# A change to a kernel

A Trainium2 kernel in raw Bass. Each change is traced through the code before it is run; then its result is given, and at the end why.

## The inputs

From the reference program:

~~~python
D_MODEL = 1024
BATCH = 1
SEQ = 1024
DEPTH = 1
DEC_BATCH = 1
DEC_SEQ = 64
PAST_LEN = 256
CHUNK = 64
MIX_WIDTH = D_MODEL
RWKV_WIDTH = MIX_WIDTH // 2
RWKV_HEAD = 64
RWKV_HEADS = RWKV_WIDTH // RWKV_HEAD
DECAY_LORA = 32
AAA_LORA = 32
GATE_LORA = 64
GLA_WIDTH = MIX_WIDTH - RWKV_WIDTH
GLA_HEADS = 4
GLA_DV = GLA_WIDTH // GLA_HEADS
GLA_DK = GLA_DV // 2
GLA_KEY_WIDTH = GLA_HEADS * GLA_DK
GLA_GATE_RANK = 16
GLA_TAU = 16.0
RWKV_PROJ = 3 * RWKV_WIDTH + DECAY_LORA + AAA_LORA + GATE_LORA
GLA_PROJ = 2 * GLA_KEY_WIDTH + GLA_WIDTH + GLA_GATE_RANK + GLA_WIDTH
IN_PROJ = RWKV_PROJ + GLA_PROJ
N_GROUPS = 4
EXPERTS_PER_GROUP = 4
N_EXPERTS = N_GROUPS * EXPERTS_PER_GROUP
TOP_K = 2
D_EXPERT = 512
RMS_EPS = 1e-6
LNX_EPS = 64e-5
kernel_name = "rwkv7_gla_hier_moe_streaming_step"
~~~

The reference program's inputs, by name, type and shape:

~~~text
x_prompt: float32 [1, 1024, 1024]
x_sample: float32 [1, 64, 1024]
c_prompt: float32 [1, 1024]
c_sample: float32 [1, 1024]
state_rwkv_shift: float32 [1, 1, 1664]
state_rwkv_wkv: float32 [1, 1, 8, 64, 64]
state_gla_kv: float32 [1, 1, 4, 64, 128]
w_ada: float32 [1, 1024, 6144]
b_ada: float32 [1, 6144]
norm1_g: float32 [1, 1024]
norm2_g: float32 [1, 1024]
w_in: float32 [1, 1024, 3216]
mu_shift: float32 [1, 1664]
w0: float32 [1, 512]
w_decay_up: float32 [1, 32, 512]
a0: float32 [1, 512]
w_a_up: float32 [1, 32, 512]
w_g_up: float32 [1, 64, 512]
k_k: float32 [1, 512]
k_a: float32 [1, 512]
r_k: float32 [1, 8, 64]
lnx_w: float32 [1, 512]
lnx_b: float32 [1, 512]
w_gla_gate_up: float32 [1, 16, 256]
b_gla_gate: float32 [1, 256]
gla_norm_g: float32 [1, 512]
w_out: float32 [1, 1024, 1024]
w_router_group: float32 [1, 1024, 4]
b_router_group: float32 [1, 4]
w_router_expert: float32 [1, 1024, 16]
b_router_expert: float32 [1, 16]
w_expert_gate: float32 [1, 16, 1024, 512]
w_expert_up: float32 [1, 16, 1024, 512]
w_expert_down: float32 [1, 16, 512, 1024]
w_ada_final: float32 [1024, 2048]
b_ada_final: float32 [2048]
normf_g: float32 [1024]
~~~

## The kernel

This version passes the check below. Parts that the changes do not touch are left out, as marked.

~~~python
from contextlib import ExitStack
import concourse.bass as bass
from concourse import mybir
F32 = mybir.dt.float32
I32 = mybir.dt.int32
U32 = mybir.dt.uint32
ALU = mybir.AluOpType
ACT = mybir.ActivationFunctionType
AX_X = mybir.AxisListType.X
P = 128
D = 1024
KT = D // P
# ... lines 13 to 18 left out
NJ = RW // P
# ... lines 20 to 23 left out
DE = 512
# ... lines 25 to 41 left out
NBO = max((2 * T - sum(S_MAIN + tail_of(p) for p in range(k)) + k * (S_OVER - 1)) // S_OVER for k in range(2, NE + 1))
NBO += -NBO % 8
NPASS = NBO // 2
NTILE = T_OVER + NPASS
RMS_EPS, LNX_EPS = 1e-6, 64e-5
DECAY_SCALE = -0.6065306597126334
F_A, F_B, F_K, F_R, F_V, F_WG, F_BG = [NJ * i for i in range(7)]
# ... lines 49 to 54 stand in the diff
for _name, _n in (("mu", 13), ("w0", 4), ("a0", 4), ("kk", 4), ("ka", 4), ("rk", 4), ("lw", 4), ("lb", 4),
                  ("bg", 2), ("gn", 4), ("n1", 8), ("sh", 13)):
    PC[_name] = _rows
    _rows += _n
NPAR = _rows
def build(nc, a, o, debug=None):
    ctx = ExitStack()
    with ctx:
# ... lines 63 to 68 left out
        d = {
            "scores": dram("block_scores", (2, 16, 4 * DIAG)),
            "inverse": dram("block_inverse", (2, 64, 256)),
            "mod": dram("mod_rows", (2, 8 * D)),
            "feat": dram("feature_major", (F_TILES * P, T)),
            "x1": dram("x_after_mixer", (T, D)),
            "h2": dram("moe_input", (T, D)),
            "y": dram("expert_rows", (NTILE * P, D)),
        }
        banks = ctx.enter_context(nc.psum_tensor("banks", [P, 8 * 512], F32))
        psum = [banks[:, 512 * i:512 * i + 512] for i in range(8)]
        c = {
            "ident": sb("ident", [P, P]), "ones": sb("ones", [P, P]), "headones": sb("headones", [P, P]),
            "after": sb("after", [P, P]),
# ... lines 83 to 87 left out
            "cT": sb("cT", [P, KT, 32]),
# ... lines 89 to 103 left out
        with nc.sbuf_tensor("feats0", [P, F_TILES, P], F32) as feats0:
# ... lines 105 to 110 left out
        with nc.sbuf_tensor("final_rows", [P, 2, 3, D], F32) as final_rows:
# ... lines 112 to 120 left out
def substitution(pool, U, N, V, part, strict, ident, m, then, last):
    G_ = pool
    then(G_.tensor_tensor(N[0:m], U[0:m], strict[0:m], ALU.mult))
    then(G_.tensor_tensor(V[0:m], N[0:m], ident[0:m], ALU.add))
    for r in range(14, 0, -1):
        shape = [m, r, 15 - r]
        to = part[0:m, 0:r * (15 - r)].rearrange("p (s t) -> p s t", s=r)
        rows = V[0:m, 0:r, r + 1:16]
        then(G_.tensor_tensor(to, N[0:m, 0:r, r:r + 1].to_broadcast(shape), V[0:m, r:r + 1, r + 1:16].to_broadcast(shape), ALU.mult))
        add = G_.tensor_tensor(rows, rows, to, ALU.add)
# ... lines 131 to 133 left out
def keep_running(pe, bank, ident, count):
    for _ in range(count):
        pe.matmul(bank[:, 0:P], ident[:, :], ident[:, :], start=True, stop=True)
def over4(mask):
    return mask.unsqueeze(1).to_broadcast([mask.shape[0], 4, mask.shape[1]])
def need(eng, sem, value):
    if not isinstance(value, int) or value > 0:
        eng.wait_ge(sem, value)
def reg(eng, value):
    return value if isinstance(value, int) else eng.to_reg(value)
def modulation_block(nc, a, d, c, psum):
    with nc.cleanup_on_exit(), ExitStack() as ctx:
# ... lines 146 to 152 left out
        cs = sb("cs", [2, D])
        ce = sb("ce", [2, D])
        cT = c["cT"]
        prow = sb("prow", [P, P])
        xin = sb("xin", [P, NT, D])
        sq = sb("sq", [P, D])
# ... lines 159 to 182 left out
        mod_done = sem("mod_done")
# ... lines 184 to 218 left out
        def _(pool):
            nc.gpsimd.memset(cT[:, :, :], 0.0).then_inc(cT_zeroed, 1)
# ... lines 221 to 230 left out
            nc.gpsimd.affine_select(out=c["ident"][:, :], in_=c["ones"][:, :], pattern=[[1, P]], compare_op=ALU.is_equal,
# ... lines 232 to 243 left out
            for g in range(2):
                for q in range(4):
                    pool.dma_start(brow[32 * q:32 * q + 32, g, :], a["b_ada"][:, 1024 * g + 256 * q:1024 * g + 256 * q + 256].to_broadcast([32, 256])).then_inc(b_loaded, 16)
# ... lines 247 to 254 left out
        def _(pe):
            pe.wait_ge(ident_made, 1)
            pe.wait_ge(c_step, 4)
            for k in range(KT):
                mm = pe.transpose(psum[6][:, 2 * k:2 * k + 2], cs[:, k * P:(k + 1) * P], c["ident"][0:2, 0:2])
            mm.then_inc(c_turned, 1)
            pe.wait_ge(cT_ready, 1)
            def x_tile(n):
                m = rows_of(n)
                pe.wait_ge(xn_ready, n + 1)
                for h in range(2):
                    need(pe, x_read[h], n - 1)
                    for q in range(4):
                        mm = pe.transpose(x_b[n % 2][h][:, q * P:q * P + m], xin[0:m, n, (4 * h + q) * P:(4 * h + q + 1) * P],
                                          c["ident"][0:m, 0:m])
                    mm.then_inc(x_turned[h], 1)
            def mod_group(g):
                for q in range(KT):
                    if q % 4 == 0:
                        pe.wait_ge(w_loaded[g][q // 4], 16)
                    for r in range(4):
                        mm = pe.matmul(mod_b[g][32 * r:32 * r + 32, 0:256], cT[:, q, :], W[:, g, q, 256 * r:256 * r + 256],
                                       start=q == 0, stop=q == KT - 1)
                mm.then_inc(mod_done, 1)
            def turn_row(g):
                pe.wait_ge(row_ready, g + 1)
                for h in range(2):
                    mm = pe.transpose(row_b[g][:, P * h:P * h + P], modrow[:, g, P * h:P * h + P], c["ident"][:, :])
# ... lines 283 to 286 left out
            pe.transpose(psum[7][:, 0:NPAR], prow[0:NPAR, :], c["ident"][0:NPAR, 0:NPAR]).then_inc(p_turned, 1)
# ... lines 288 to 293 left out
        def _(act):
# ... lines 295 to 302 left out
            def rstd_of(n):
# ... lines 304 to 308 left out
                nc.scalar.activation(rstd[0:m, n:n + 1], ss[0:m, n:n + 1], ACT.Ln, scale=1.0 / D, bias=eps[0:m, :]).then_inc(log_ready, 1)
# ... lines 310 to 327 left out
        def _(dve):
# ... lines 329 to 332 left out
            nc.vector.tensor_copy(cT[:, :, 0:2], psum[6][:, 0:2 * KT].rearrange("p (k b) -> p k b", b=2)).then_inc(cT_ready, 1)
# ... lines 334 to 355 left out
            for half in range(2):
                q = slice(64 * half, 64 * half + 64)
                nc.vector.tensor_copy(c["ident64"][q, :], c["ident"][q, q]).then_inc(mask_step, 1)
# ... lines 359 to 361 left out
            for half in range(2):
                q = slice(64 * half, 64 * half + 64)
                nc.vector.tensor_tensor(c["level"][q, :, :], c["level"][q, :, :], c["after"][q, q].unsqueeze(1).to_broadcast([64, 2, 64]), ALU.mult).then_inc(mask_step, 1)
            dve.wait_ge(mask_step, 13)
            dve.wait_ge(b_loaded, 128)
            for g in range(2):
                dve.wait_ge(mod_done, g + 1)
# ... lines 369 to 376 left out
def projection_block(nc, a, d, c, banks):
    with nc.cleanup_on_exit(), ExitStack() as ctx:
        sems = {}
        def sg(name):
            if name not in sems:
                sems[name] = nc.alloc_semaphore(name=name)
            return sems[name]
# ... lines 384 to 390 left out
        w_mod = c["feats0"][:, 0:32, :].rearrange("p (k r) n -> p k (r n)", k=KT)
        b_mod = sb("b_mod", [P, P])
        mod = sb("mod", [P, P])
# ... lines 394 to 416 left out
        w_fin = a["w_ada_final"].rearrange("(k p) n -> p k n", p=P)
        b_fin = a["b_ada_final"].rearrange("(l n) -> l n", l=1)
        feat = d["feat"]
        q0, k0, v0, r0 = RP, RP + GK, RP + 2 * GK, RP + 2 * GK + GV
        g0 = r0 + GR
        GLA = {"dg": ("k", 5, r0),
               "q0": ("r", 5, q0), "k0": ("v", 6, k0), "va0": ("k", 6, v0), "vb0": ("r", 6, v0 + P), "ga0": ("v", 7, g0), "gb0": ("k", 7, g0 + P),
               "va1": ("r", 7, v0 + 2 * P), "q1": ("v", 8, q0 + P), "k1": ("k", 8, k0 + P), "ga1": ("r", 8, g0 + 2 * P), "gb1": ("v", 9, g0 + 3 * P),
               "vb1": ("k", 9, v0 + 3 * P)}
        block = ctx.enter_context(nc.Block())
# ... lines 427 to 437 stand in the diff
        def of_row(buf, i, rows=slice(0, P), at=0):
            if i == 0:
                return buf[rows, at:at + 704].rearrange("p (c t) -> p c t", c=2)
            return buf[rows, at + 704:at + T]
        def tiles(ap):
            return ap[:, X1].rearrange("p (n t) -> p n t", t=P)
# ... lines 444 to 446 left out
        def _(sp):
            def w_load(n, at, m=P):
                sp.dma_start(W[n][:, :, 0:m], w_in[:, :, bass.ds(at, m)]).then_inc(sg("w_loaded_" + n), 16)
            def gla_load(name):
                slot, use, at = GLA[name]
                sp.wait_ge(sg(slot + "_done"), use - 1)
# ... lines 453 to 461 stand in the diff
                need(sp, sg("g_done"), j)
                for lo, hi, name in ((0, 32, "w_decay_up"), (32, 64, "w_a_up"), (64, 128, "w_g_up")):
                    sp.dma_start(up[lo:hi, :], a[name][0][:, bass.ds(j * P, P)]).then_inc(sg("up_loaded"), 16)
            sp.sem_inc(sg("w_loaded_v"), 16)
            w_load("k", RW)
            w_load("r", 0)
# ... lines 468 to 474 left out
            for j in range(NJ):
                mod_load(j, 0)
# ... lines 477 to 481 left out
                else:
                    gla_load("dg")
                    gla_load("q0")
                mod_load(j, 1)
                if j < NJ - 1:
                    sp.wait_ge(sg("v_done"), j + 2)
# ... lines 488 to 496 stand in the diff
                sp.wait_ge(sg("made_" + n), ready)
                sp.dma_start(feat[row * P:row * P + P, :], out[n][:, :]).then_inc(sg(f"last_{n}_stored"), 16)
# ... lines 499 to 505 stand in the diff
            fetch(0, F_QD)
            store("K", F_KI + 1, NJ + 2)
            store("W", F_SG + 2, NJ + 2)
            for n in "AR":
                sp.wait_ge(sg("stored_" + n), 16 * (NJ + 2))
            for n in "BK":
# ... lines 512 to 522 left out
        def _(pool):
# ... lines 524 to 542 left out
            pool.wait_ge(sg("masks16"), 4)
            nc.gpsimd.tensor_tensor(part16[:, 16:24], part16[:, 0:8], part16[:, 8:16], ALU.mult).then_inc(sg("masks16"), 1)
            pool.wait_ge(sg("masks16"), 5)
            nc.gpsimd.tensor_tensor(c["quarter"][:, :], part16[:, 16:20], part16[:, 20:24], ALU.add).then_inc(sg("masks16"), 1)
            pool.wait_ge(sg("masks16"), 6)
            def store(n, row, src, ready):
                need(pool, sg("made_" + n), ready)
# ... lines 550 to 561 stand in the diff
                mod_store(j, 0)
                mod_store(j, 1)
                need(pool, sg("v_mixed"), 2 * j + 2)
                pool.dma_start(feat[bass.ds((F_V + j) * P, P), :], mix["v"][:, :]).then_inc(sg("stored_V"), 16)
                for n, f in (("W", F_WG), ("G", F_BG), ("A", F_A), ("B", F_B), ("K", F_K), ("R", F_R)):
                    store(n, f + j, out[n], j + 1)
            for j in range(NJ):
                features(j)
            mod_store(NJ - 1, 2)
# ... lines 571 to 581 left out
            for u in range(2):
                pool.dma_start(d["inverse"][u], V16[64 * u:64 * u + 64, :, :].rearrange("p s t -> p (s t)")).then_inc(sg("first_V16_out"), 16)
            store("K", F_KI, out["K"], NJ + 1)
            store("A", F_GV, out["A"], NJ + 1)
            store("B", F_GV + 1, out["B"], NJ + 1)
            store("W", F_SG, out["W"], NJ + 1)
            store("A", F_GV + 2, out["A"], NJ + 2)
# ... lines 589 to 595 stand in the diff
            return banks[0:rows, 512 * (first + i):512 * (first + i) + hi - lo]
        @block.tensor
        def _(pe):
            def project(dst, w):
                for i, (lo, hi) in enumerate(CHUNKS):
                    for q in range(KT):
                        mm = pe.matmul(out_of(dst, i), w[:, q, :], hT[:, q, lo:hi], start=q == 0, stop=q == KT - 1)
                return mm
            def raise_rank(dst, lo_row, hi_row, src):
                for i, (lo, hi) in enumerate(CHUNKS):
                    mm = pe.matmul(out_of(dst, i), up[lo_row:hi_row, :], src[lo_row:hi_row, lo:hi], start=True, stop=True)
                return mm
            def head_sums(dst, src):
                for i, (lo, hi) in enumerate(CHUNKS):
                    mm = pe.matmul(out_of(dst, i), c["headones"][:, :], src[:, lo:hi], start=True, stop=True)
                return mm
# ... lines 612 to 619 stand in the diff
                                       start=q == 0, stop=q == KT - 1)
                if ks[-1] == KT - 1:
                    mm.then_inc(sg("ada_done"), 1)
            def raise_two(src):
                for i, (lo, hi) in enumerate(CHUNKS):
                    w_mm = pe.matmul(out_of(A, i), up[0:32, :], src[0:32, lo:hi], start=True, stop=True)
                    a_mm = pe.matmul(out_of(B, i), up[32:64, :], src[32:64, lo:hi], start=True, stop=True)
# ... lines 627 to 641 left out
                for u in range(2):
                    for v in range(1 + u):
                        at = slice(64 * v, 64 * v + 64) if u else slice(SEQ, T)
                        mm = pe.matmul(banks[64 * v:64 * v + 64, 7 * 512 + 64 * (2 * u + g):7 * 512 + 64 * (2 * u + g) + 64],
                                       out["B"][q, at], out["A"][q, at], start=True, stop=True)
                mm.then_inc(sg("diagonal_done"), 1)
            def features(j):
# ... lines 649 to 656 stand in the diff
                project(B, W["r"]).then_inc(sg("r_done"), 1)
                if j:
                    diagonal(j - 1, 0)
                mod_turn(j, 0, range(0, KT // 2))
                need(pe, sg("k_read"), 2 * j + 2)
                need(pe, sg("r_read"), 2 * j + 2)
                pe.wait_ge(sg("lora_made"), 3)
# ... lines 664 to 667 left out
                mod_turn(j, 0, range(KT // 2, KT))
# ... lines 669 to 674 left out
                mod_turn(j, 1)
# ... lines 676 to 703 left out
            mod_turn(NJ - 1, 2)
# ... lines 705 to 840 left out
        def _(dve):
# ... lines 842 to 857 left out
            def centre(i):
# ... lines 859 to 862 left out
                need(dve, sg("mid_taken"), 2 * i + 2)
                nc.vector.tensor_tensor(tiles(b), tiles(b), mid[:, 0:NP].unsqueeze(2).to_broadcast([P, NP, P]), ALU.subtract).then_inc(sg("b_centred"), 1)
                nc.vector.tensor_scalar(b[:, X2], b[:, X2], mid[:, NP:NT], None, ALU.subtract).then_inc(sg("b_centred"), 1)
                need(dve, sg("b_centred"), 2 * i + 2)
            def ends(dst, i, at):
                need(dve, sg("ep_made"), i + 1)
                d2 = dst[:, at, :].rearrange("p a n -> p (a n)")
# ... lines 870 to 878 stand in the diff
            dve.wait_ge(sg("lora_made"), 3)
            def features(j):
                dve.wait_ge(sg("k_read"), 2 * j + 2)
                dve.wait_ge(sg("k_before"), j + 1)
                need(dve, sg("k_squared"), j)
# ... lines 884 to 891 stand in the diff
                dve.wait_ge(sg("w_read"), j + 1)
                nc.vector.tensor_scalar(sig_w[:, :], sig_w[:, :], DECAY_SCALE, None, ALU.mult).then_inc(sg("ld_made"), 1)
                dve.wait_ge(sg("ld_made"), j + 1)
                need(dve, sg("em_made"), j)
                nc.vector.tensor_tensor_scan(b[:, :], reset[:, :], sig_w[:, :], 0.0, ALU.mult, ALU.add).then_inc(sg("b_summed"), 1)
                mod_add(j, 0)
                centre(j)
# ... lines 899 to 911 left out
                mod_add(j, 1)
# ... lines 913 to 979 left out
            mod_add(NJ - 1, 2)
# ... lines 981 to 984 left out
def recurrence_block(nc, a, o, d, c, psum):
    with nc.cleanup_on_exit(), ExitStack() as ctx:
        sems = {}
        def sg(name):
            if name not in sems:
                sems[name] = nc.alloc_semaphore(name=name)
            return sems[name]
        def sb(name, shape, dt=F32):
            return ctx.enter_context(nc.sbuf_tensor("mixer_" + name, shape, dt))
        ident, ones, headones = c["ident"], c["ones"], c["headones"]
# ... lines 995 to 1013 left out
        w_out = sb("w_out", [P, KT, D])
        wr = sb("wr", [P, KT, NG + NE])
        rbias = sb("rbias", [P, NG + NE])
        rows = sb("rows", [P, 3, D])
        rows_s = sb("rows_s", [P, 3, 512])
        HALF = ((slice(0, DEC), slice(0, 512)), (slice(DEC, P), slice(512, D)))
        x, x1, h2 = [sb(n, [P, D]) for n in ("x", "x1", "h2")]
# ... lines 1021 to 1056 left out
        def feats_of(n):
            return (f"feats{n % 2}_loaded", 32 * ((n + 1) // 2) + 16 * (1 - n % 2))
        def gates_of(n):
            return (f"gates{n % 2}_loaded", 32 * ((n + 1) // 2))
        @block.sync
        def _(sp):
# ... lines 1063 to 1074 left out
            def load_feats(n):
# ... lines 1076 to 1078 left out
                for lo, hi in ((0, 20), (28, 36)):
                    sp.dma_start(feats[u][:, lo:hi, :], feat[:, lo:hi, cols]).then_inc(sg(f"feats{u}_loaded"), 16)
            def load_gates(n):
# ... lines 1082 to 1084 left out
                for lo, hi in ((20, 28), (36, 40)):
                    sp.dma_start(feats[u][:, lo:hi, :], feat[:, lo:hi, cols]).then_inc(sg(f"gates{u}_loaded"), 16)
# ... lines 1087 to 1090 left out
            def store_inverse(n):
                w(sp, "V16_made", n - 1)
                w(sp, f"blocks{n % 2}_loaded", 16 * (n // 2))
                sp.dma_start(d["inverse"][n % 2], V16[:, :, :].rearrange("p s t -> p (s t)")).then_inc(sg("V16_out"), 16)
            def load_blocks(n, m):
# ... lines 1096 to 1098 left out
                sp.dma_start(blocks[0:m, n % 2], of_tile[0:m]).then_inc(sg(f"blocks{n % 2}_loaded"), 16)
# ... lines 1100 to 1110 left out
            def row(i, at):
                sp.dma_start(rows[:, i, :], d["mod"][0:1, at * D:(at + 1) * D].to_broadcast([P, D])).then_inc(sg("rows_loaded"), 16)
                for q, cols in HALF:
                    sp.dma_start(rows_s[q, i, :], d["mod"][1:2, at * D + cols.start:at * D + cols.stop].to_broadcast([DEC, 512])).then_inc(sg("rows_loaded"), 16)
# ... lines 1115 to 1117 left out
            def second_loads():
# ... lines 1119 to 1122 left out
                sp.dma_start(rbias[:, 0:NG], a["b_router_group"].to_broadcast([P, NG])).then_inc(sg("router_loaded"), 16)
                sp.dma_start(rbias[:, NG:], a["b_router_expert"].to_broadcast([P, NE])).then_inc(sg("router_loaded"), 16)
                part_of_w_out(0)
                part_of_w_out(1)
            def third_loads():
                part_of_w_out(2)
                part_of_w_out(3)
                sp.dma_start(h2[:, :], a["norm2_g"].to_broadcast([P, D])).then_inc(sg("rows_loaded"), 16)
                for q, cols in HALF:
                    sp.dma_start(x1[q, 0:512], a["norm2_g"][:, cols].to_broadcast([DEC, 512])).then_inc(sg("rows_loaded"), 16)
# ... lines 1133 to 1177 left out
        def _(pe):
            def turn(bank, src, m, n1, name):
                for j in range(src.shape[1]):
                    mm = pe.transpose(bank[0:m, j * P:(j + 1) * P], src[:, j, 0:m], ident[:, :])
# ... lines 1182 to 1200 left out
            def back(n0, n):
# ... lines 1202 to 1233 left out
                def ht(half):
                    def run():
# ... lines 1236 to 1243 left out
                        for q in range(4):
                            mm = pe.transpose(b_[:, q * P:(q + 1) * P], h2[:, (4 * half + q) * P:(4 * half + q + 1) * P], ident[:, :])
# ... lines 1246 to 1270 left out
                def ht_sample():
                    w(pe, "ATT1_read", n + 1)
                    w(pe, "h2_made", n0)
                    for q in range(4):
                        mm = pe.transpose(psum[7][:, q * P:q * P + P], h2[:, q * P:q * P + P], ident[:, :])
# ... lines 1276 to 1482 left out
            def turn_state(i):
                pe.wait_ge(sg("S_made"), (1, NT)[i])
                pe.wait_ge(sg("SA_read"), (1, NT)[i])
                for j in range(NJ):
                    mm = pe.transpose(psum[6][0:64, j * P:(j + 1) * P], S[:, j, :], ident[:, :])
                mm.then_inc(sg("S_turned"), 1)
            def turn_first_state():
                pe.wait_ge(sg("state_loaded"), 48)
                pe.wait_ge(sg("TGV_read"), 1)
                for j in range(NJ):
                    mm = pe.transpose(psum[7][:, j * 64:(j + 1) * 64], state_in[0:64, j * P:(j + 1) * P], ident[0:64, 0:64])
# ... lines 1494 to 1533 left out
        def _(act):
# ... lines 1535 to 1542 left out
            def back(n0, m):
# ... lines 1544 to 1552 left out
                def norm():
# ... lines 1554 to 1557 left out
                    rsqrt(st[0:m, 1:2], st[0:m, 0:1], 1.0 / D, 1, m, "x1_log", "x1_rstd", n0)
# ... lines 1559 to 1561 left out
                def norm_sample():
# ... lines 1563 to 1565 left out
                    rsqrt(st[:, 1:2], psum[4][:, 0:1], 1.0 / D, 1, P, "x1_log", "x1_rstd", n0)
# ... lines 1567 to 1680 left out
        def _(dve):
# ... lines 1682 to 1752 left out
            def front(n, u, m, n0, n1, n2, m_next):
# ... lines 1754 to 1756 left out
                def scaled_states():
# ... lines 1758 to 1760 left out
                    for v in range(2):
# ... lines 1762 to 1764 left out
                        else:
                            nc.vector.tensor_tensor(Ss[q, :, q], S[q, :, :], c["decay_mid"][q, :, at].to_broadcast([64, NJ, 64]), ALU.mult).then_inc(sg("Ss_made"), 1)
                    w(dve, "O_done", n0)
                    w(dve, "G_made", n0)
                    for v in range(2):
# ... lines 1770 to 1772 left out
                        else:
                            nc.vector.tensor_tensor(Gs[q, v::2, :], G[q, :, :], c["gla_mid"][q, :, at].to_broadcast([64, 2, P]), ALU.mult).then_inc(sg("Gs_made"), 1)
# ... lines 1775 to 1780 left out
                def spread(n, m):
                    w(dve, f"blocks{n % 2}_loaded", 16 * (n // 2 + 1))
# ... lines 1783 to 1785 left out
                    V.tensor_tensor(base, blocks[0:m, n % 2].unsqueeze(2).to_broadcast([m, 8, 4, 16]),
                                    c["quarter"][0:m, :].unsqueeze(1).unsqueeze(3).to_broadcast([m, 8, 4, 16]), ALU.mult).then_inc(sg("TX_made"), 1)
# ... lines 1788 to 1803 left out
                def attention():
                    for g in range(2):
                        w(dve, f"ATT{g}_done", n1)
                        w(dve, "O_done", n0)
                        V.tensor_tensor(ATT[0:m, :].rearrange("p (j g b) -> p g j b", j=2, g=2)[:, g, :, 0:m],
                                        psum[6 + g][0:m, 0:256].rearrange("p (j b) -> p j b", j=2)[:, :, 0:m],
                                        c["upto"][0:m, 0:m].unsqueeze(1).to_broadcast([m, 2, m]), ALU.mult).then_inc(sg(f"ATT{g}_read"), 1)
# ... lines 1811 to 1851 left out
                nc.vector.tensor_tensor(G[:, :, :], G[:, :, :], c["gla_end"][:, :, at].to_broadcast([P, 2, P]), ALU.mult).then_inc(sg("G_made"), 1)
# ... lines 1853 to 1863 left out
                nc.vector.tensor_tensor(S[:, :, :], S[:, :, :], c["decay_end"][:, :, at].to_broadcast([P, NJ, 64]), ALU.mult).then_inc(sg("S_made"), 1)
# ... lines 1865 to 1879 left out
def experts_block(nc, a, d, c, psum, final_rows):
    with nc.cleanup_on_exit(), ExitStack() as ctx:
        sems = {}
        def sg(name):
            if name not in sems:
                sems[name] = nc.alloc_semaphore(name="moe_" + name)
            return sems[name]
        def sb(name, shape, dt=F32):
            return ctx.enter_context(nc.sbuf_tensor("moe_" + name, shape, dt))
        ident, ones, after, logits, share = c["ident"], c["ones"], c["after"], c["logits"], c["share"]
# ... lines 1890 to 1902 left out
        either, sum1, sum2 = [sb(n, [P, PAD + NT, NE]) for n in ("either", "sum1", "sum2")]
# ... lines 1904 to 1920 left out
        be, slot_f = sb("be", [P, NBO]), sb("slot_f", [P, NT, 2])
# ... lines 1922 to 1925 left out
        wg, wu = [sb(n, [P, 2, KT, DE]) for n in ("wg", "wu")]
        wd = sb("wd", [P, 2, DE // P, D])
        xg, xgo = sb("xg", [P, 2, D]), sb("xgo", [P, D])
        idx = sb("idx", [P, 1], I32)
        xT = sb("xT", [P, 2, KT, S_MAX])
        xTt, xTo = sb("xTt", [P, KT, P]), sb("xTo", [P, KT, P])
        at_pos = xT[:, :, :, :].rearrange("p u k s -> p (u k s)")[:, 0:2 * NT * P].rearrange("p (n i c) -> p n i c", n=NT, i=2)
        sil, hid = [sb(n, [P, DE // P, S_MAX]) for n in ("sil", "hid")]
        found = sil[:, :, :].rearrange("p a s -> p (a s)")[:, 0:2 * NE * NE].rearrange("p (i e n) -> p i e n", i=2, e=NE)
# ... lines 1935 to 1940 stand in the diff
        TILES = []
        for p_ in range(NE):
            if tail_of(p_) and TAIL_AT[p_] % P == 0:
                TILES.append(("tail", TAIL_AT[p_] // P))
            TILES.append(("main", p_))
        def tail_tile(g):
            return TILES.index(("tail", g))
# ... lines 1948 to 1969 left out
        def _(sp):
            def load(e, u, before):
                w(sp, "gate_done", before)
                sp.dma_start(wg[:, u], gate[:, bass.ds(e, 1)].rearrange("p e k n -> p (e k) n")).then_inc(sg(f"gate{u}_loaded"), 16)
                w(sp, "up_done", before)
                sp.dma_start(wu[:, u], up[:, bass.ds(e, 1)].rearrange("p e k n -> p (e k) n")).then_inc(sg(f"up{u}_loaded"), 16)
                w(sp, "down_done", before)
                sp.dma_start(wd[:, u], down[:, bass.ds(e, 1)].rearrange("p e k n -> p (e k) n")).then_inc(sg(f"down{u}_loaded"), 16)
            def tail_out(p):
                if tail_of(p) == 0:
                    return
                sp.wait_ge(sg("ytail_read"), p + 1)
                n, by = tail_of(p), wide(p)
                cols = 8 * by
                row = T_TAIL * P + TAIL_AT[p]
# ... lines 1985 to 1997 stand in the diff
                        sp.dma_start(d["y"][T_TAIL * P + lo:T_TAIL * P + hi, :], xTo[0:hi - lo, :, :].rearrange("p k n -> p (k n)")).then_inc(sg("y_zeroed"), 16)
                    for r in range(2):
                        for i, at in enumerate((5, 7, 6)):
                            sp.dma_start(final_rows[:, r, i, :], d["mod"][r:r + 1, at * D:(at + 1) * D].to_broadcast([P, D])).then_inc(sg("rows_loaded"), 16)
                    sp.dma_start(xgo[:, :], a["normf_g"].rearrange("(l n) -> l n", l=1).to_broadcast([P, D])).then_inc(sg("rows_loaded"), 16)
                load(sp.value_load(order[0:1, p:p + 1], min_val=0, max_val=NE - 1), p % 2, p - 1)
# ... lines 2004 to 2013 left out
        def _(pool):
# ... lines 2015 to 2030 left out
            def take(i):
# ... lines 2032 to 2034 left out
                pool.indirect_dma_start(out=xg[:, i % 2, :], out_offset=None, in_=d["h2"],
                                        in_offset=bass.IndirectOffsetOnAxis(ap=plan_token[:, col:col + 1], axis=0)).then_inc(sg(f"x{i % 2}_loaded"), 16)
# ... lines 2037 to 2063 left out
        @block.tensor
        def _(pe):
            def flat(v, lo):
                return v[:, lo:lo + NT, :].rearrange("p n e -> p (n e)")
            pe.wait_ge(sg("pads_made"), 3)
            pe.wait_ge(sg("either_made"), 1)
            pe.matmul(psum[0][:, 0:NT * NE], after[:, :], flat(either, PAD), start=True, stop=False)
# ... lines 2071 to 2076 stand in the diff
                for i in range(2):
                    mm = pe.matmul(psum[2][:, 0:NTILE], at_pos[:, n, i, :], at_tile[:, n, i, :],
                                   start=n == 0 and i == 0, stop=n == NT - 1 and i == 1)
            mm.then_inc(sg("plan_done"), 1)
            def turn(xt, h):
                for q in range(4):
                    mm = pe.transpose(psum[3 + h][:, q * P:(q + 1) * P], xt[:, (4 * h + q) * P:(4 * h + q + 1) * P], ident[:, :])
                mm.then_inc(sg(f"turned{h}"), 1)
            def turn_tile(i, tails):
                pe.wait_ge(sg(f"x{i % 2}_loaded"), 16 * (i // 2 + 1))
# ... lines 2087 to 2098 left out
            def gate_up(p):
# ... lines 2100 to 2103 left out
                pe.wait_ge(sg(f"gate{u}_loaded"), loaded)
                w(pe, "sil_made", 2 * p - 1)
                product(p, wg, psum[0], 0).then_inc(sg("gate_half"), 1)
                pe.wait_ge(sg(f"up{u}_loaded"), loaded)
                w(pe, "hid_made", 2 * p - 1)
                product(p, wu, psum[1], 0).then_inc(sg("up_half"), 1)
                if new_tail(p) is not None:
                    turn_tile(tail_tile(new_tail(p)), p)
                w(pe, "sil_made", 2 * p)
                product(p, wg, psum[2], 2).then_inc(sg("gate_done"), 1)
                w(pe, "hid_made", 2 * p)
                product(p, wu, psum[7], 2).then_inc(sg("up_done"), 1)
# ... lines 2116 to 2121 stand in the diff
                        pe.wait_ge(sg("hid_made"), 2 * p + 1 + q // 2)
                        mm = pe.matmul(psum[5 + h][:, :], hid[:, q, 0:S_MAIN], wd[:, u, q, 512 * h:512 * h + 512], start=q == 0, stop=q == DE // P - 1)
                    if h == 0 or n:
                        mm.then_inc(sg("rows_done"), 1)
                if n:
                    pe.wait_ge(sg("turn0_read"), main_tile(min(p + 1, NE - 1)) + 1)
                    for q in range(DE // P):
                        for g in range(P // by):
                            mm = pe.matmul(psum[3][by * g:by * g + n, 0:8 * by], hid[:, q, S_MAIN:S_MAIN + n], wd[:, u, q, 8 * by * g:8 * by * (g + 1)],
                                           start=q == 0, stop=q == DE // P - 1)
                mm.then_inc(sg("down_done"), 1)
            def over_pass(k):
# ... lines 2134 to 2144 left out
                for u in range(2):
                    for h in range(2):
                        w(pe, f"turn{h}_read", now)
                    for name, wt, bank, done, read, reado in (("gate", wg, psum[2 * u], "gate_done", "sil_made", "silo_made"),
                                                              ("up", wu, psum[1 + 6 * u], "up_done", "hid_made", "hido_made")):
                        pe.wait_ge(sg(read), 2 * NE - 1 + u)
                        w(pe, reado, at[u])
                        w(pe, f"{name}{u}_loaded", loaded)
# ... lines 2153 to 2157 left out
                for u in range(2):
                    w(pe, "hido_made", at[u + 2])
                    w(pe, "hoT_made", at[u + 1])
                    for q in range(2):
                        mm = pe.transpose(psum[4][:, q * P:(q + 1) * P], hido[:, u, q * P:(q + 1) * P], ident[:, :])
                    mm.then_inc(sg("hido_turned"), 1)
                    w(pe, "hoT_made", at[u + 2])
                    w(pe, f"down{u}_loaded", loaded)
                    pe.wait_ge(sg("y_read"), 2 * NE - 1 + u)
                    w(pe, "yo_read", at[u])
                    for q in range(DE // P):
                        for g in range(2):
                            mm = pe.matmul(psum[5 + u][64 * g:64 * g + 64, :], hoT[:, u, q % 2, 64 * (q // 2):64 * (q // 2) + 64],
# ... lines 2171 to 2177 stand in the diff
                gate_up(p)
                if p + 1 < NE:
                    turn_tile(main_tile(p + 1), min(p, len(TAILED)))
                down_rows(p)
            pe.sem_inc(sg("hido_turned"), 2)
            passes(pe, over_pass)
        @block.scalar
        def _(act):
# ... lines 2186 to 2227 left out
            def over_pass(k):
# ... lines 2229 to 2234 left out
                for u in range(2):
                    w(act, "gate_done", act.to_reg(2 * k + NE + u + 1))
                    w(act, "hido_made", at[u])
                    nc.scalar.activation(silo[:, u, :], psum[2 * u][:, 0:256], ACT.Silu).then_inc(sg("silo_made"), 1)
                for u in range(2):
                    w(act, "down_done", act.to_reg(2 * k + NE + u + 1))
                    nc.scalar.copy(yo[:, u, :], psum[5 + u][:, :]).then_inc(sg("yo_read"), 1)
                    w(act, "yo_read", at[u + 2])
                    for g in range(2):
                        act.dma_start(d["y"][bass.ds(2 * S_OVER * k + T_OVER * P + S_OVER * u, S_OVER), 512 * g:512 * g + 512],
                                      yo[64 * g:64 * g + 64, u, :]).then_inc(sg("yo_stored"), 16)
                w(act, "yo_stored", act.to_reg(64 * k + 64))
# ... lines 2247 to 2252 stand in the diff
            act.sem_inc(sg("yo_read"), 2)
            passes(act, over_pass)
            for u in range(2):
                act.wait_ge(sg(f"y{u}_stored"), 16 * NE // 2)
            act.wait_ge(sg("tails_out"), 1)
            act.wait_ge(sg("y_zeroed"), 16 * (NPASS + len(GAPS)))
            act.sem_inc(sg("all_stored"), 1)
        @block.vector
        def _(dve):
# ... lines 2262 to 2266 left out
            def wide(v, shape):
                return v.unsqueeze(2).to_broadcast(shape)
# ... lines 2269 to 2271 left out
            def by_group(v):
                return v.unsqueeze(3).to_broadcast(E16)
            def by_member(v):
                return v.unsqueeze(2).to_broadcast(E16)
            def places(v):
                then(V.tensor_tensor(ahead[:, :, :, :], v.unsqueeze(2).to_broadcast(E44), v.unsqueeze(3).to_broadcast(E44), ALU.subtract))
                then(V.tensor_tensor(beats[:, :, :, :], ahead[:, :, :, :], earlier[:, :, :].unsqueeze(1).to_broadcast(E44), ALU.is_gt))
# ... lines 2279 to 2298 left out
            def each(v):
                return v[:, :].unsqueeze(1).to_broadcast(ALL)
# ... lines 2301 to 2306 left out
            then(V.tensor_tensor(loads, total.unsqueeze(1).to_broadcast(ALL2), total.unsqueeze(2).to_broadcast(ALL2), ALU.subtract))
            then(V.tensor_tensor(loads, loads, earlier16[:, :, :], ALU.is_gt))
            then(reduce(place[:, :], loads, ALU.add))
            then(V.tensor_tensor(loads, place[:, :].unsqueeze(2).to_broadcast(ALL2), count[:, 0:NE].unsqueeze(1).to_broadcast(ALL2), ALU.is_equal))
            then(V.tensor_tensor(found[0:1, 0, :, :], loads[0:1].rearrange("p e n -> p n e"), count[0:1, 0:NE].unsqueeze(1).to_broadcast([1, NE, NE]), ALU.mult))
            then(reduce(order_f[0:1, :], found[0:1, 0, :, :], ALU.add))
            V.tensor_copy(order[0:1, :], order_f[0:1, :]).then_inc(sg("order_made"), 1)
            then(V.tensor_tensor(found[:, :, :, :], loads.unsqueeze(1).to_broadcast([P, 2, NE, NE]), c["by_place"][:, :, :].unsqueeze(2).to_broadcast([P, 2, NE, NE]), ALU.mult))
# ... lines 2315 to 2334 left out
            then(V.tensor_tensor(taken[:, :, :, :], slot[:, :, :].unsqueeze(2).to_broadcast([P, NT, 2, NE]), chosen[:, :, :, :], ALU.mult))
# ... lines 2336 to 2342 left out
            then(V.tensor_tensor(by_choice, count_i[:, 0:NTILE].unsqueeze(1).to_broadcast([P, 2 * NT, NTILE]),
                                 choices(tile_i[:, :, :]).to_broadcast([P, 2 * NT, NTILE]), ALU.is_equal))
            dve.wait_ge(sg("token_made"), 2)
            V.tensor_tensor(at_tile[:, :, :, :].rearrange("p n i b -> p n (i b)"), at_tile[:, :, :, :].rearrange("p n i b -> p n (i b)"),
                            token[:, :].unsqueeze(2).to_broadcast([P, NT, 2 * NTILE]), ALU.mult).then_inc(sg("tiles_hot"), 1)
            for n in range(0, NT, 3):
                V.tensor_tensor(at_pos[:, n:n + 3, :, :].rearrange("p n i c -> p (n i) c"), count_i[:, :].unsqueeze(1).to_broadcast([P, 6, P]),
                                choices(pos_i[:, n:n + 3, :]).to_broadcast([P, 6, P]), ALU.is_equal).then_inc(sg("pos_hot"), 1)
# ... lines 2351 to 2371 left out
            then(V.tensor_tensor(ended[:, :, :], end[:, :].unsqueeze(1).to_broadcast([P, NBO, NE]),
                                 count[:, 0:NBO].unsqueeze(2).to_broadcast([P, NBO, NE]), ALU.is_le))
# ... lines 2374 to 2401 left out
            def over_pass(k):
# ... lines 2403 to 2408 left out
                for u in range(2):
                    w(dve, "up_done", dve.to_reg(2 * k + NE + u + 1))
                    w(dve, "silo_made", at[u + 2])
                    w(dve, "hido_turned", at[u])
                    V.tensor_tensor(hido[:, u, :], silo[:, u, :], psum[1 + 6 * u][:, 0:256], ALU.mult).then_inc(sg("hido_made"), 1)
                for u in range(2):
                    w(dve, "hido_turned", at[u + 2])
                    w(dve, "down_done", dve.to_reg(2 * k + NE + u - 1))
# ... lines 2417 to 2422 stand in the diff
                    dve.wait_ge(sg("rows_loaded"), 112)
                    for r in range(2):
                        V.scalar_tensor_tensor(final_rows[:, r, 1, :], final_rows[:, r, 1, :], 1.0, xgo[:, :], ALU.add, ALU.mult).then_inc(sg("rows_made"), 1)
            dve.sem_inc(sg("hido_made"), 2)
            dve.sem_inc(sg("hoT_made"), 2)
            passes(dve, over_pass)
def combine_block(nc, a, o, d, c, rows, banks):
    with nc.cleanup_on_exit(), ExitStack() as ctx:
        sems = {}
        def sg(name):
            if name not in sems:
                sems[name] = nc.alloc_semaphore(name="final_" + name)
            return sems[name]
        def sb(name, shape, dt=F32):
            return ctx.enter_context(nc.sbuf_tensor("final_" + name, shape, dt))
        y1, y2, x = [sb(n, [P, NT, D]) for n in ("y1", "y2", "x")]
# ... lines 2439 to 2442 left out
        slots, share, ident = c["slots"], c["share"], c["ident"]
# ... lines 2444 to 2454 left out
        def _(sp):
            for n, m in TILES:
                sp.wait_ge(sg(f"y{max(n - 2, 0)}_loaded"), 32)
                sp.dma_start(x[0:m, n, :], d["x1"][n * P:n * P + m, :]).then_inc(sg(f"x{n}_loaded"), 16)
# ... lines 2459 to 2472 left out
        def _(pool):
            nc.gpsimd.memset(eps[:, :], RMS_EPS).then_inc(sg("eps_made"), 1)
            for n, m in TILES:
                for i, y in enumerate((y1, y2)):
                    pool.indirect_dma_start(out=y[0:m, n, :], out_offset=None, in_=d["y"],
                                            in_offset=bass.IndirectOffsetOnAxis(ap=slots[0:m, n, i:i + 1], axis=0)).then_inc(sg(f"y{n}_loaded"), 16)
# ... lines 2479 to 2483 left out
        def _(pe):
            for r in range(2):
                mm = pe.transpose(banks[0:13, 7 * 512 + r * P:7 * 512 + (r + 1) * P], c["shifts"][:, :, r], ident[:, :])
            mm.then_inc(sg("shifts_turned"), 1)
            for n, m in TILES:
                pe.wait_ge(sg("diag_made"), 2 * n + 2)
                pe.wait_ge(sg(f"y{n}_loaded"), 32)
# ... lines 2491 to 2499 left out
        def _(act):
# ... lines 2501 to 2503 left out
            for n, m in TILES:
                for i in range(2):
                    nc.scalar.activation(diag[:, n, i, :], ident[:, :], ACT.Copy, scale=share[:, n, i:i + 1]).then_inc(sg("diag_made"), 1)
            act.wait_ge(sg("eps_made"), 1)
            for n, m in TILES:
# ... lines 2509 to 2511 left out
                nc.scalar.activation(st[0:m, n, 1:2], st[0:m, n, 0:1], ACT.Ln, scale=1.0 / D, bias=eps[0:m, :]).then_inc(sg("log_made"), 1)
# ... lines 2513 to 2515 left out
        def _(dve):
            V = nc.vector
            def head(n, m):
# ... lines 2519 to 2521 left out
                dve.wait_ge(sg(f"x{n}_loaded"), 16)
# ... lines 2523 to 2537 left out
INPUTS = ["x_prompt", "x_sample", "c_prompt", "c_sample", "state_rwkv_shift", "state_rwkv_wkv", "state_gla_kv",
# ... lines 2539 to 2541 left out
          "w_expert_gate", "w_expert_up", "w_expert_down", "w_ada_final", "b_ada_final", "normf_g"]
OUTPUTS = [(1, SEQ, D), (1, DEC, D), (1, 1, RP), (1, 1, 8, 64, 64), (1, 1, 4, 64, 128),
# ... lines 2544 to 2557 left out
~~~

## The check

Each version is built for the chip and then run in the instruction-level simulator with its race detector on. The run must end, and the outputs must be finite and agree with the reference within bounds. A version can fail by a data race, a semaphore race, a deadlock, NaN or inf, wrong values, a read of memory that it has not written, or a refusal by the build. The simulator fills memory that was never written with NaN and refuses most reads of bytes that still belong to an earlier tile.

## Change 1, to the kernel above

~~~diff
--- before.py
+++ after.py
@@ -49,6 +49,7 @@
 F_QD, F_KI, F_GV, F_SG = 28, 30, 32, 36
 F_TILES = 40
 W_FIRST = F_TILES - 8
+LAST_FINAL = 3
 F_EARLY = F_GV + 3
 PC = {}
 _rows = 0
@@ -427,11 +428,14 @@
         def gla_done(eng, name):
             slot, use, _ = GLA[name]
             eng.wait_ge(sg(slot + "_done"), use)
+        def piece(j, u):
+            return 2 * j + u
+        PIECES = 2 * NJ + 1
         def mod_piece(j, u):
             if u < 2:
                 at = 2 * D + D * j + 512 * u
                 return w_ada, a["b_ada"], at, at
-            return w_fin, b_fin, 512 * j, 6 * D + 512 * j
+            return w_fin, b_fin, 512 * LAST_FINAL, 6 * D + 512 * LAST_FINAL
         def of_bank(first, i, rows=P):
             three = banks[0:rows, 512 * first:512 * first + 1536].rearrange("p (c t) -> p c t", c=3)
             return three[:, 0:2, 0:352] if i == 0 else three[:, 2, 0:T - 704]
@@ -453,9 +457,9 @@
                 w_load(slot, at, GR if name == "dg" else P)
             def mod_load(j, u):
                 w_, b_, at, _ = mod_piece(j, u)
-                need(sp, sg("ada_done"), 3 * j + u)
+                need(sp, sg("ada_done"), piece(j, u))
                 sp.dma_start(w_mod[:, :, :], w_[:, :, bass.ds(at, 512)]).then_inc(sg("ada_loaded"), 16)
-                need(sp, sg("ada_added"), 3 * j + u)
+                need(sp, sg("ada_added"), piece(j, u))
                 for r in range(4):
                     sp.dma_start(b_mod[32 * r:32 * r + 32, :], b_[:, bass.ds(at + P * r, P)].to_broadcast([32, P])).then_inc(sg("ada_loaded"), 16)
             def up_load(j):
@@ -488,9 +492,10 @@
                     w_load("v", 2 * RW + (j + 1) * P)
                 else:
                     gla_load("k0")
-                mod_load(j, 2)
                 if j < NJ - 1:
                     up_load(j + 1)
+                else:
+                    mod_load(j, 2)
             for name in ("va0", "vb0", "ga0", "gb0", "va1", "q1", "k1", "ga1", "gb1", "vb1"):
                 gla_load(name)
             def store(n, row, ready):
@@ -499,7 +504,7 @@
             def fetch(lo, hi):
                 sample = feat.rearrange("(f p) t -> p f t", p=P)[:, lo:hi, SEQ:T]
                 sp.dma_start(c["feats0"][:, lo:hi, 0:DEC], sample).then_inc(sg("first_fetched"), 16)
-            sp.wait_ge(sg("ada_done"), 3 * NJ)
+            sp.wait_ge(sg("ada_done"), PIECES)
             for n in "ABKRWG":
                 sp.wait_ge(sg("stored_" + n), 16 * NJ)
             sp.wait_ge(sg("stored_V"), 16 * NJ)
@@ -550,12 +555,10 @@
                 pool.dma_start(feat[bass.ds(row * P, P), :], src[:, :]).then_inc(sg("stored_" + n), 16)
             def mod_store(j, u):
                 *_, at = mod_piece(j, u)
-                need(pool, sg("ada_added"), 3 * j + u + 1)
+                need(pool, sg("ada_added"), piece(j, u) + 1)
                 for r in range(4):
                     pool.dma_start(d["mod"][:, bass.ds(at + P * r, P)], mod[32 * r:32 * r + 2, :]).then_inc(sg("ada_stored"), 16)
             def features(j):
-                if j:
-                    mod_store(j - 1, 2)
                 if j == NJ - 1:
                     pool.wait_ge(sg("k_done"), NJ)
                     nc.gpsimd.memset(W["k"][:, :, GR:32], 0.0).then_inc(sg("dg_zeroed"), 1)
@@ -589,7 +592,7 @@
             store("G", F_SG + 1, out["G"], NJ + 1)
             store("R", F_QD + 1, out["R"], NJ + 2)
             pool.wait_ge(sg("stored_V"), 16 * NJ)
-            pool.wait_ge(sg("ada_stored"), 64 * 3 * NJ)
+            pool.wait_ge(sg("ada_stored"), 64 * PIECES)
             pool.wait_ge(sg("first_V16_out"), 32)
         def out_of(first, i, rows=P):
             lo, hi = CHUNKS[i]
@@ -612,8 +615,8 @@
             def mod_turn(j, u, ks=range(KT)):
                 if ks[0] == 0:
                     pe.wait_ge(sg("lora_made"), 3)
-                    need(pe, sg("ada_loaded"), 240 * j + 80 * (u + 1))
-                    need(pe, sg("ada_added"), 3 * j + u)
+                    need(pe, sg("ada_loaded"), 80 * (piece(j, u) + 1))
+                    need(pe, sg("ada_added"), piece(j, u))
                 for q in ks:
                     for r in range(4):
                         mm = pe.matmul(mod_bank[32 * r:32 * r + 32, :], c["cT"][:, q, :], w_mod[:, q, P * r:P * r + P],
@@ -649,8 +652,6 @@
                 need(pe, sg("w_loaded_k"), 16 * (j + 1))
                 need(pe, sg("g_read"), j)
                 project(A, W["k"]).then_inc(sg("k_done"), 1)
-                if j:
-                    mod_turn(j - 1, 2)
                 need(pe, sg("w_loaded_r"), 16 * (j + 1))
                 need(pe, sg("lora_read"), 2)
                 need(pe, sg("bonus_used"), j)
@@ -870,9 +871,9 @@
                 nc.vector.tensor_copy(d2[:, 0:NP], tiles(ep)[:, :, P - 1]).then_inc(sg("end_made"), 1)
                 nc.vector.tensor_copy(d2[:, NP:NT], ep[:, T - 1:T]).then_inc(sg("end_made"), 1)
             def mod_add(j, u):
-                need(dve, sg("ada_done"), 3 * j + u + 1)
-                need(dve, sg("ada_loaded"), 240 * j + 80 * (u + 1))
-                need(dve, sg("ada_stored"), 64 * (3 * j + u))
+                need(dve, sg("ada_done"), piece(j, u) + 1)
+                need(dve, sg("ada_loaded"), 80 * (piece(j, u) + 1))
+                need(dve, sg("ada_stored"), 64 * piece(j, u))
                 nc.vector.tensor_tensor(mod[:, :], mod_bank, b_mod[:, :], ALU.add).then_inc(sg("ada_added"), 1)
             dve.wait_ge(sg("lora_read"), 3)
             token_mix("v", kk, par[:, PC["mu"] + 12:PC["mu"] + 13], "lora_mixed", slice(12, 13), 0)
@@ -884,8 +885,6 @@
                 token_mix("k", mix["k"], col("mu", j + 4), "k_mixed", bass.ds(4 + j, 1), 3 * j + 1)
                 dve.wait_ge(sg("k_mixed"), 2 * j + 2)
                 nc.vector.tensor_scalar(kk[:, :], mix["k"][:, :], col("kk", j), None, ALU.mult).then_inc(sg("kk_made"), 1)
-                if j:
-                    mod_add(j - 1, 2)
                 dve.wait_ge(sg("r_read"), 2 * j + 2)
                 dve.wait_ge(sg("r_before"), j + 1)
                 token_mix("r", mix["r"], col("mu", j), "r_mixed", bass.ds(j, 1), 3 * j + 2)
@@ -1935,6 +1934,11 @@
         silo, hido = [sb(n, [P, 2, 256]) for n in ("silo", "hido")]
         hoT = sb("hoT", [P, 2, 2, P])
         yrow, ytail, yo = sb("yrow", [P, 2, D]), sb("ytail", [P, 2, 512]), sb("yo", [P, 2, 512])
+        w_mod = [wg[:, 1], wu[:, 1], wd[:, 1].rearrange("p k (h n) -> p (k h) n", h=2)]
+        b_mod = silo[:, :, :].rearrange("p u n -> p (u n)")[:, 0:P * LAST_FINAL]
+        mod = hido[:, :, :].rearrange("p u n -> p (u n)")[:, 0:P * LAST_FINAL]
+        w_fin = a["w_ada_final"].rearrange("(k p) n -> p k n", p=P)
+        b_fin = a["b_ada_final"].rearrange("(l i r n) -> r l i n", l=1, r=4, n=P)
         gate = a["w_expert_gate"].rearrange("l e (k p) n -> p (l e) k n", p=P)
         up = a["w_expert_up"].rearrange("l e (k p) n -> p (l e) k n", p=P)
         down = a["w_expert_down"].rearrange("l e (k p) n -> p (l e) k n", p=P)
@@ -1985,13 +1989,19 @@
                 for g in range(P // by):
                     sp.dma_start(d["y"][row:row + n, cols * g:cols * (g + 1)],
                                  ytail[by * g:by * g + n, p % 2, 0:cols]).then_inc(sg(f"ytail{p % 2}_stored"), 16)
+            for i in range(LAST_FINAL):
+                sp.dma_start(w_mod[i], w_fin[:, :, 512 * i:512 * i + 512]).then_inc(sg("mod_loaded"), 16)
+            for r in range(4):
+                sp.dma_start(b_mod[32 * r:32 * r + 32, :].rearrange("p (i n) -> p i n", n=P), b_fin[r][:, 0:LAST_FINAL, :].to_broadcast([32, LAST_FINAL, P])).then_inc(sg("mod_bias_loaded"), 16)
             sp.wait_ge(sg("order_made"), 1)
             for p in range(NE):
                 if p == 1:
+                    sp.wait_ge(sg("mod_done"), LAST_FINAL)
                     for u in range(2):
                         sp.wait_ge(sg(f"x{u}_loaded"), 16)
                 if p == 5:
                     sp.wait_ge(sg("zero_made"), 1)
+                    sp.wait_ge(sg("mod_stored"), 64)
                     for i in range(NPASS):
                         sp.dma_start(d["y"][(T_OVER + i) * P:(T_OVER + i + 1) * P, :], xTo[:, :, :].rearrange("p k n -> p (k n)")).then_inc(sg("y_zeroed"), 16)
                     for lo, hi in GAPS:
@@ -2071,6 +2081,14 @@
             pe.wait_ge(sg("summed"), 1)
             pe.matmul(psum[1][:, 0:NE], ones[:, :], sum2[:, PAD + NP, :], start=True, stop=True).then_inc(sg("counted"), 1)
             pe.matmul(psum[0][:, 0:NT * NE], ones[:, :], flat(sum2, PAD - 1), start=False, stop=True).then_inc(sg("ranked"), 1)
+            for i in range(LAST_FINAL):
+                pe.wait_ge(sg("mod_loaded"), 16 * (i + 1))
+                for q in range(KT):
+                    for r in range(4):
+                        mm = pe.matmul(psum[6][32 * r:32 * r + 32, P * i:P * i + P], c["cT"][:, q, :], w_mod[i][:, q, P * r:P * r + P],
+                                       start=q == 0, stop=q == KT - 1)
+                mm.then_inc(sg("mod_done"), 1)
+            keep_running(pe, psum[5], ident, 12)
             pe.wait_ge(sg("tiles_hot"), 1)
             for n in range(NT):
                 pe.wait_ge(sg("pos_hot"), n // 3 + 1)
@@ -2116,6 +2134,8 @@
             def down_rows(p):
                 u, n, by = p % 2, tail_of(p), wide(p)
                 pe.wait_ge(sg(f"down{u}_loaded"), 16 * (p // 2 + 1))
+                if p == 0:
+                    pe.wait_ge(sg("mod_added"), 1)
                 for h in range(2):
                     w(pe, "y_read", 2 * p - 1 + h)
                     for q in range(DE // P):
@@ -2171,7 +2191,7 @@
                                            wd[:, u, q, 512 * g:512 * g + 512], start=q == 0, stop=q == DE // P - 1)
                     mm.then_inc(sg("down_done"), 1)
             pe.wait_ge(sg("plan_made"), 1)
-            keep_running(pe, psum[6], ident, 11)
+            keep_running(pe, psum[5], ident, 11)
             turn_tile(0, 0)
             turn_tile(1, 0)
             for p in range(NE):
@@ -2247,6 +2267,10 @@
                 act.sem_inc(sg("pass_stored"), 1)
             put_tail(0)
             put_main(0)
+            act.wait_ge(sg("mod_added"), 1)
+            for r in range(4):
+                act.dma_start(d["mod"][:, 6 * D:6 * D + 512 * LAST_FINAL].rearrange("b (i n) -> b i n", n=512)[:, :, P * r:P * r + P],
+                              mod[32 * r:32 * r + 2, :].rearrange("p (i n) -> p i n", n=P)).then_inc(sg("mod_stored"), 16)
             for p in range(NE):
                 expert(p)
             act.sem_inc(sg("silo_made"), 2)
@@ -2417,6 +2441,9 @@
                     V.tensor_copy(hoT[:, u, :, :], psum[4][:, 0:256].rearrange("p (a b) -> p a b", a=2)).then_inc(sg("hoT_made"), 1)
             put_tail(0)
             put_main(0)
+            dve.wait_ge(sg("mod_done"), LAST_FINAL)
+            dve.wait_ge(sg("mod_bias_loaded"), 64)
+            V.tensor_tensor(mod, psum[6][:, 0:P * LAST_FINAL], b_mod, ALU.add).then_inc(sg("mod_added"), 1)
             for p in range(NE):
                 expert(p)
                 if p == 6:
~~~

### Trace

1. Hunks in the diff's order.
- Constant `LAST_FINAL = 3`.
- Projection: `piece(j, u) = 2*j + u`, `PIECES = 9`; `mod_piece(·,2)` is fixed at column 1536 of `w_fin`.
- `mod_load`: thresholds on `ada_done`, `ada_added`. The load of (j,2) happens only for j = 3.
- `ada_done` final wait becomes 9.
- Pool: `mod_store` thresholds; `mod_store(j-1,2)` removed; final `ada_stored` is 64*9.
- PE: `mod_turn` thresholds; `mod_turn(j-1,2)` removed.
- DVE: `mod_add` thresholds; `mod_add(j-1,2)` removed.
- Experts: views `w_mod` (on `wg[:,1]`, `wu[:,1]`, `wd[:,1]`), `b_mod` on `silo`, `mod` on `hido`, `w_fin`, `b_fin`.
- SP: three weight loads on `mod_loaded`, four bias loads on `mod_bias_loaded`, waits on `mod_done` and `mod_stored`.
- PE: three groups into `psum[6]`, `mod_done`, `keep_running` on `psum[5]`, a `mod_added` wait in `down_rows(0)`, and the later `keep_running` moved to `psum[5]`.
- ACT: four stores on `mod_stored`. DVE: the add, `mod_added`.

2. Projection counts. The piece order is (0,0)=0, (0,1)=1, (1,0)=2, …, (3,1)=7, (3,2)=8. Each `mod_load` adds 16 + 4*16 = 80 to `ada_loaded`, so `80 * (piece + 1)` gives 80, 160, …, 720. Each `mod_store` adds 64, and 64*9 = 576 matches the pool's last wait. `ada_done` ends at 9 = `PIECES`. SP, PE, DVE and pool all walk the same sequence.

3. Can `ada_loaded` be filled by a later load? Load p+1 begins after `need(sp, sg("ada_done"), p+1)`, and that increment follows the PE's own wait for 80*(p+1). At each wait, the increments issued so far add up to exactly the threshold, so the total is unambiguous.

4. Waits lost with the removed blocks. On PE, `mod_turn(j-1,2)` carried waits on `lora_made`, `ada_loaded` and `ada_added`; `mod_turn(j,0)` still carries all three before it writes `mod_bank`, with `ada_added` >= 2j. On DVE, `mod_add(j-1,2)` carried waits on `ada_done`, `ada_loaded`, `ada_stored`; `mod_add(j,0)` repeats them. On pool, the next store waits `piece + 1`. The definition of `mod_bank` is left out, but in the old order `diagonal(j-1,0)` could already run beside the read in `mod_add(j-1,2)`, so the removal adds no overlap there.

5. Does SP deadlock in projection? `mod_load(3,2)` waits `ada_done` 8, reached by `mod_turn(3,1)`, whose inputs were loaded just before it. Its place relative to the GLA loads for j = 3 is as it was. No cycle shows.

6. Shapes in experts. `wg[:, 1]` and `wu[:, 1]` are [128, 8, 512]; `wd[:, 1]` is [128, 4, 1024], viewed as [128, 8, 512]. `b_fin` splits 2048 as i = 4, r = 4, n = 128, so `b_fin[r][:, 0:3, :]` takes element 512i + 128r + n, the same columns as the matmul slice `P*r` of piece i. The store's destination is [2, 3, 128] at 6*D + 512i + 128r, its source likewise [2, 3, 128]. With the projection's piece 3 all of rows 6 and 7 is written.

7. `psum[6]`: three groups of 128 columns, in four quadrants. Does `start` at i = 1 spoil i = 0? The Trainium skill's PSUM page says `first_mm` clears bits, not data, over the bank × quadrants written; group 0 is complete by then, and its data stays for the DVE read of columns 0:384. Within one i the four r groups lie in separate quadrants. The operand is one PSUM and one SBUF input on VectorE, which is legal.

8. Reuse of `psum[6]`: its next writer is `down_rows`, h = 1, which waits `mod_added` 1 at p = 0. `keep_running` now writes `psum[5]`, next written on the same PE by h = 0. Gate, up and turn banks are 0, 1, 2, 7, 3, 4. Ordered.

9. Reuse of the SBUF views. SP's `load` at p = 1 overwrites slot 1 after `mod_done` 3. `silo` is written by ACT only in `over_pass`, after ACT's own `mod_added` wait. `hido` is written by DVE in `over_pass`; DVE has waited `rows_loaded` 112, and those loads were issued after SP's `mod_stored` 64. The read of `d["mod"]` into `final_rows` lies behind that same wait.

10. Cycle in experts? `mod_done` depends only on loads and on PE work before `tiles_hot`, which itself waits for `pads_made`, `either_made` and `summed`. DVE's `mod_added` comes after `put_main(0)`, fed by `turn_tile`, and PE needs it only in `down_rows(0)`. ACT waits for it before `expert(0)`. The bodies of `put_*` are left out; the printed lines show no cycle.

11. Semaphores of the new loads. `mod_bias_loaded` is waited on at 64 and `mod_stored` at 64, both the full totals. `mod_loaded` differs: SP runs
`sp.dma_start(w_mod[i], ...).then_inc(sg("mod_loaded"), 16)` for i = 0, 1, 2 with no wait between, so all three can be in flight. PE runs `pe.wait_ge(sg("mod_loaded"), 16 * (i + 1))`, that is 16, 32, 48.

12. Is 16 proof that load 0 landed? The DMA page of the Trainium skill says that each copy's 16 comes as separate increments from independent SDMA engines, that completion is not FIFO per issuing engine, and that two DMAs in flight on one semaphore can satisfy the earlier one's threshold. With load 0 at 13 and load 1 at 3 the value is 16 while part of `wg[:, 1]` is unwritten; PE then reads it. At 32 loads 1 and 2 mix the same way; only 48 is sound.

13. Does another line order them? Between the three starts there is none, and PE has no other wait on the weights. Elsewhere the printed kernel gives concurrent transfers separate names, such as `x{n}_loaded` and `w_loaded[g][q // 4]`, or gates each start. The waits at 16 and 32 can therefore be met by different increments.

14. Weighing. Counts, shapes, bank reuse and the reuse of `silo`, `hido` and slot 1 hold. The one fault is `mod_loaded`: partial thresholds over three unordered DMAs. Its consequence may be a read of unlanded weights, but the first thing a race detector meets is the ambiguous wait itself. Forecast: failure by a semaphore race at the PE's wait for 16.

Verdict before the run: it fails with a semaphore race (chance of passing: 12 in 100).

### Result

The version failed with a semaphore race.

~~~text
SemaphoreRace: PE (I-9720) waits for semaphore $100 moe_mod_loaded >= 16, which can be met by SP (I-8875) (incremented it to 16) and also by SP (I-8877) (incremented it to 48): on hardware the wait may pass after either.
~~~

## Trying a fix

Step 12 found this: PE I-9720 waits for `moe_mod_loaded` ($100) >= 16, which SP's I-8875 (to 16) or I-8877 (to 48) can meet. Repair must tie each wait to its own load; one semaphore per piece does so without holding the first group for all three.

~~~diff
--- before.py
+++ after.py
@@ -1991,5 +1991,5 @@
                                  ytail[by * g:by * g + n, p % 2, 0:cols]).then_inc(sg(f"ytail{p % 2}_stored"), 16)
             for i in range(LAST_FINAL):
-                sp.dma_start(w_mod[i], w_fin[:, :, 512 * i:512 * i + 512]).then_inc(sg("mod_loaded"), 16)
+                sp.dma_start(w_mod[i], w_fin[:, :, 512 * i:512 * i + 512]).then_inc(sg(f"mod{i}_loaded"), 16)
             for r in range(4):
                 sp.dma_start(b_mod[32 * r:32 * r + 32, :].rearrange("p (i n) -> p i n", n=P), b_fin[r][:, 0:LAST_FINAL, :].to_broadcast([32, LAST_FINAL, P])).then_inc(sg("mod_bias_loaded"), 16)
@@ -2083,5 +2083,5 @@
             pe.matmul(psum[0][:, 0:NT * NE], ones[:, :], flat(sum2, PAD - 1), start=False, stop=True).then_inc(sg("ranked"), 1)
             for i in range(LAST_FINAL):
-                pe.wait_ge(sg("mod_loaded"), 16 * (i + 1))
+                pe.wait_ge(sg(f"mod{i}_loaded"), 16)
                 for q in range(KT):
                     for r in range(4):
~~~

Each of the three semaphores receives only its own load's 16, so every PE wait needs that whole transfer. `mod_bias_loaded` and `mod_stored` are already awaited at their full 64. Two more semaphores are allocated in the experts block, a small risk. A second fault, in reuse of `silo`, `hido` or `psum[6]` beside left-out lines, could still show, but the printed waits order these. A pass is likely. Chance of passing: 85 in 100.

The patched version passed the check.

The pass confirms that one name per load cures the fault in the simulator; the patched version was not run on a chip. No overlap and no part of the change is given up, and no order is added beyond what each PE group needs. The forecast's "the printed waits order these" is too broad: the bodies of `expert` are left out, so that they leave `silo` and `hido` alone rests on the run.

## Why change 1 failed

The deciding rule stands on the skill's DMA page: two DMAs in flight on one semaphore can satisfy the earlier one's threshold between them, so a wait for a partial count does not prove that the earlier one landed. Before the change the pieces shared `ada_loaded`, but SP's wait on `ada_done` held back each next weight load until PE had used the last one, and PE waited for all five loads of a piece. A chip would be exposed too, since PE could multiply by bytes of `w_mod[0]` that had not landed; that consequence is not run.

The trace in hindsight. The forecast was right. Steps 11 and 12 decided it, with step 13's point that nothing waits between the three starts. The recounts hold: 80 per piece up to 720, 64*9 = 576, the `b_fin` column 512i + 128r + n, and `mod_bias_loaded` and `mod_stored` at their full 64.

Two side statements are false by the printed code, and neither touches the verdict. Step 3 says that at each wait the increments issued so far equal the threshold. DVE's wait in `mod_add` comes after `ada_done` has reached `piece(j, u) + 1`, which also lets SP start the next `w_mod` load, so more can be issued by then. The wait is safe because those increments are ordered after the ones that it counts: PE had seen the threshold met before `ada_done` rose. Step 13 says that elsewhere concurrent transfers get separate names or gated starts, but the eight `b_loaded` loads share one name with no wait between them and are sound because DVE waits for the full 128.

Step 4 left the definition of `mod_bank` unseen and leaned on the old order; step 5 rested on the GLA loads' unchanged place, and steps 9 and 10 on bodies left out, such as those of `expert`. The pass of the patched version, which changes only the `mod_loaded` lines, settles these doubts for the simulator: no deadlock and no data race there.

To carry over. When several DMAs share one semaphore name and a consumer waits on a partial sum such as `16 * (i + 1)`, check that each later DMA's increments are ordered after that wait or after the increments that it counts. Where they are ordered after neither, wait for the full total, give each load its own semaphore, or hold back the later start.
